# A change to a kernel

A Trainium2 kernel in raw Bass. Each change is traced through the code before it is run; then its result is given, and at the end why.

## The inputs

From the reference program:

~~~python
D_MODEL = 1024
BATCH = 1
SEQ = 256
DEPTH = 2
N_MEM = 256
EPS = 1e-6
ROPE_THETA = 10000.0
ATT_HEADS = 8
ATT_KV_HEADS = 2
ATT_HEAD_DIM = D_MODEL // ATT_HEADS
IDX_HEADS = 4
IDX_DIM = 64
TOPK_MAX = 256
Q_BLOCK = 128
GDN_HEADS = 8
GDN_DK = 128
GDN_DV = 128
CONV_K = 4
CHUNK = 64
XATT_HEADS = 4
XATT_HEAD_DIM = D_MODEL // XATT_HEADS
FF_DIM = -(-8 * D_MODEL // (3 * 256)) * 256
A_Q = ATT_HEADS * ATT_HEAD_DIM
A_KV = ATT_KV_HEADS * ATT_HEAD_DIM
I_Q = IDX_HEADS * IDX_DIM
I_K = IDX_DIM
I_W = IDX_HEADS
B_QK = GDN_HEADS * GDN_DK
B_V = GDN_HEADS * GDN_DV
B_QKV = 2 * B_QK + B_V
B_A = GDN_HEADS
B_B = GDN_HEADS
G_A = A_Q
G_B = B_V
IN_SPLITS = (A_Q, A_KV, A_KV, I_Q, I_K, I_W, B_QKV, B_A, B_B, G_A, G_B)
IN_COLS = A_Q + 2 * A_KV + I_Q + I_K + I_W + B_QKV + B_A + B_B + G_A + G_B
kernel_name = "hybrid_dsa_gdn_parallel_block"
_drawn_inputs = setup_inputs
def setup_inputs(seed: int = 0) -> dict:
    key = jax.random.key(seed)
    ks = jax.random.split(key, 24)
    f32 = jnp.float32
    def dense(k, shape, fan_in):
        return jax.random.normal(k, shape, f32) * (fan_in ** -0.5)
    def gain(k):
        return 1.0 + 0.02 * jax.random.normal(k, (DEPTH, D_MODEL), f32)
    x = jax.random.normal(ks[0], (BATCH, SEQ, D_MODEL), f32)
    mem = jax.random.normal(ks[1], (BATCH, N_MEM, D_MODEL), f32)
    offsets = jax.random.randint(ks[2], (BATCH, 1), 0, 1024, dtype=jnp.int32)
    positions = offsets + jnp.arange(SEQ, dtype=jnp.int32)[None, :]
    dt = jnp.exp(jax.random.uniform(ks[6], (DEPTH, GDN_HEADS), f32,
                                    jnp.log(0.001), jnp.log(0.1)))
    return {
        "x": x,
        "mem": mem,
        "positions": positions,
        "norm_mix_pre": gain(ks[3]),
        "w_in": dense(ks[4], (DEPTH, D_MODEL, IN_COLS), D_MODEL),
        "conv_w": 0.5 * jax.random.normal(ks[5], (DEPTH, CONV_K, B_QKV), f32),
        "a_log": jnp.log(jax.random.uniform(ks[7], (DEPTH, GDN_HEADS), f32, 1.0, 16.0)),
        "dt_bias": dt + jnp.log(-jnp.expm1(-dt)),
        "gdn_norm": 1.0 + 0.02 * jax.random.normal(ks[8], (DEPTH, GDN_DV), f32),
        "w_out": dense(ks[9], (DEPTH, A_Q, D_MODEL), A_Q),
        "norm_mix_post": gain(ks[10]),
        "norm_x_pre": gain(ks[11]),
        "norm_mem": gain(ks[12]),
        "w_xq": dense(ks[13], (DEPTH, D_MODEL, D_MODEL), D_MODEL),
        "w_xkv": dense(ks[14], (DEPTH, D_MODEL, 2 * D_MODEL), D_MODEL),
        "w_xo": dense(ks[15], (DEPTH, D_MODEL, D_MODEL), D_MODEL),
        "norm_x_post": gain(ks[16]),
        "norm_ffn_pre": gain(ks[17]),
        "w_gu": dense(ks[18], (DEPTH, D_MODEL, 2 * FF_DIM), D_MODEL),
        "w_down": dense(ks[19], (DEPTH, FF_DIM, D_MODEL), FF_DIM),
        "norm_ffn_post": gain(ks[20]),
    }
def setup_inputs(seed=0):
    import zlib
    import numpy as np
    out = dict(_drawn_inputs(seed))
    spreads = {}
    factors = {'norm_x_pre': 3.009, 'norm_x_post': 2.948, 'norm_ffn_post': 3.622}
    for name, (base, spread) in spreads.items():
        noise = np.random.default_rng([zlib.crc32(name.encode()), seed]).standard_normal(out[name].shape)
        drawn = base * np.exp(spread * noise) if base else spread * noise
        out[name] = __import__('jax').numpy.asarray(drawn.astype(out[name].dtype))
    for name, factor in factors.items():
        out[name] = (out[name] * factor).astype(out[name].dtype)
    return out
~~~

## The kernel

This version passes the check below. Parts that the changes do not touch are left out, as marked.

~~~python
from contextlib import ExitStack
import numpy as np
import concourse.bass as bass
from concourse import mybir
ALU = mybir.AluOpType
ACT = mybir.ActivationFunctionType
AX_X = mybir.AxisListType.X
F32 = mybir.dt.float32
F32R = mybir.dt.float32r
BF16 = mybir.dt.bfloat16
I32 = mybir.dt.int32
P = 128
D = 1024
KT = D // P
S = 256
TILES = S // P
DEPTH = 2
EPS = 1e-6
THETA = 10000.0
HEADS, KV_HEADS, DH = 8, 2, 128
# ... lines 21 to 23 left out
G_HEADS = 8
# ... lines 25 to 45 left out
HALVES = 2 * len(STREAM)
RING = 3
# ... lines 48 to 59 stand in the diff
PI = 3.141592653589793
TWO_PI_1 = 6.28125
# ... lines 62 to 65 left out
ROUND = 12582912.0
SBUF_START, SBUF_END = 16512, 229312
# ... lines 68 to 73 stand in the diff
        self.plan, self.sem, self.name, self.before, self.count = plan, sem, name, before, 0
    def mark(self, what):
        self.count += 1
        self.plan.marks[self.name, what] = self.count
        self.plan.totals[self.name] = max(self.count, self.plan.totals.get(self.name, 0))
# ... lines 79 to 85 stand in the diff
            start = top[0] if at is None else places[at.name] + 4 * skip
            t = nc.alloc_sbuf_tensor_at(f"sb_{name}", [P, cols], dt, offset=start, align_bytes=32)
# ... lines 88 to 93 left out
        def steps(name, before=0):
            return Steps(plan, ctx.enter_context(nc.semaphore(name)), name, before)
        def sem(name):
            return ctx.enter_context(nc.semaphore(name))
# ... lines 98 to 103 left out
        vx_t = sb("vx", D * TILES)
        rope_t = sb("rope_tables", 4 * S)
        const_t = sb("const", N_CONST)
# ... lines 107 to 111 left out
        y_t = sb("y", D * TILES)
        gates_t = sb("gates", 2 * D * TILES)
        conv_t = sb("conv", 3 * D * TILES)
        th_t = sb("th", 1024)
        sq_t = sb("sq", 1024)
        decay_t = sb("decay", 2048)
        attn_t = sb("attn", 2048)
        m_t = sb("m", 2048)
        ra_t = sb("region_a", 2048)
# ... lines 121 to 133 left out
        psum = ctx.enter_context(nc.psum_tensor("psum", [P, 8, 512], F32))
# ... lines 135 to 143 left out
        vx = vx_t[:, :].rearrange("p (c d) -> p c d", c=TILES)
        rope = rope_t[:, :].rearrange("p (w t) -> p w t", w=4)
# ... lines 146 to 152 stand in the diff
        neghalf = const_t[:, C_NEGHALF:C_NEGHALF + 16]
        ident_b = constb_t[:, 0:P]
        decay_bias = constb_t[:, P:5 * P]
        gates = gates_t[:, :].rearrange("p (k t) -> p k t", t=S)
        conv = conv_t[:, :].rearrange("p (k t) -> p k t", t=S)
# ... lines 158 to 160 left out
        decay, attn, m_up = grp(decay_t), grp(attn_t), grp(m_t)
# ... lines 162 to 168 left out
        t_up = grp(ra_t)
# ... lines 170 to 172 left out
        p0 = y_t[:, 0:1024].rearrange("p (h s) -> p h s", h=HEADS)
        pt1 = rc_t[:, :].rearrange("p (h t) -> p h t", h=HEADS)
# ... lines 175 to 180 stand in the diff
        o_tok = grp(m_t)
        kT = kd_t[:, :].rearrange("p (g t) -> p g t", g=KV_HEADS)
# ... lines 183 to 192 left out
        ss, rs = tiny(2), tiny(2)
# ... lines 194 to 201 left out
        ss_kq = tiny(32).rearrange("p (c b) -> p c b", c=TILES)
        rk, v_scale, d_k, m_scale, o_eps, k_scale0 = two(), two(), two(), two(), two(), tiny(8)
# ... lines 204 to 210 left out
        consts_loaded, masks_loaded, x_loaded, pos_loaded = (sem(f"{n}_loaded") for n in ("consts", "masks", "x", "pos"))
# ... lines 212 to 223 left out
        pe_gdn = steps("pe_gdn")
# ... lines 225 to 228 left out
        act_gate = steps("act_gate")
        act_conv = steps("act_conv")
        act_att = steps("act_att")
        act_gdn = steps("act_gdn")
# ... lines 233 to 237 left out
        dve_conv = steps("dve_conv")
        dve_att = steps("dve_att")
        dve_gdn = steps("dve_gdn")
        dve_ff = steps("dve_ff")
        pool_norm = steps("pool_norm")
        x_ready = sem("x_ready")
        table = sem("table")
# ... lines 245 to 250 stand in the diff
        def tap(k, block):
            col = R_CONV + 24 * k + block
            return param_t[:, col:col + 1]
        def junk(c):
            return (sq_t, th_t)[c][:, :]
# ... lines 256 to 260 left out
        def heads(ap, m):
            return ap.unsqueeze(1).broadcast_to([P, m, ap.shape[-1]])
        def even(t, s):
            return t.rearrange("p h (b w c) -> p (h b) w c", w=2, c=s)[:, :, 0, :]
        def highs(act, layer, done, upto):
            for n in range(done[0], min(upto, HALVES + RING)):
# ... lines 267 to 269 left out
                nc.scalar.activation(high[:, k, :], raw[:, k, :], ACT.Copy).then_inc(high_ready, 1)
                done[0] = n + 1
        def lows(eng, layer, done, upto, places):
            for n in range(done[0], min(upto, HALVES + RING)):
                k = n % RING
                if k in places:
# ... lines 276 to 281 stand in the diff
            eng.wait_ge(*act_part.at(layer, ("y", j)))
            eng.tensor_tensor(flat(y_parts[1][:, 2 * j:2 * j + 2, :]), flat(y[:, 2 * j:2 * j + 2, :]),
                              flat(y_parts[0][:, 2 * j:2 * j + 2, :]).bitcast(F32), ALU.subtract).then_inc(done.sem, done.mark(("y_low", j)))
        block = ctx.enter_context(nc.Block())
        @block.sync
        def _(sp):
            sp.dma_start(mem_block(kx_t)[:, 0, :], mem_in[0:P]).then_inc(mem_loaded[0], 16)
            sp.dma_start(const_t[:, 0:N_FIRST], consts[:, 0:N_FIRST]).then_inc(consts_loaded, 16)
            sp.dma_start(mem_block(kx_t)[:, 1, :], mem_in[P:S]).then_inc(mem_loaded[1], 16)
            sp.dma_start(y_t[:, 0:S].bitcast(I32), pos_in.broadcast_to([P, S])).then_inc(pos_loaded, 16)
            for k in range(RING):
                sp.dma_start(raw[:, k, :], weights[k]).then_inc(raw_loaded[k], 16)
            sp.dma_start(x, x_in.rearrange("(c p) d -> p c d", p=P)).then_inc(x_loaded, 16)
            sp.dma_start(const_t[:, N_FIRST:], consts[:, N_FIRST:]).then_inc(masks_loaded, 16)
            sp.dma_start(constb_t[:, :], consts_b).then_inc(masks_loaded, 16)
# ... lines 297 to 306 left out
        def _(pe):
# ... lines 308 to 316 left out
            with pe.Fori(0, DEPTH) as layer:
                last = {}
                turn = [0]
                used = [0]
                def mark(done, what):
                    plan.after[what] = used[0]
                    return done.mark(what)
                def claim(what, reader, banks=range(7)):
                    b = min(banks, key=lambda b: ((b - turn[0]) % 8))
                    turn[0] = (b + 1) % 8
                    if b in last:
                        pe.wait_ge(*last[b][0].at(layer, last[b][1]))
                    last[b] = reader
                    plan.banks[what] = b
                    return psum[:, b, :]
# ... lines 332 to 347 left out
                def wide(key, act, reader, banks=range(7)):
                    o = claim(key, reader, banks)
                    for b in range(2):
                        mm = wide_half(o[:, b * S:(b + 1) * S], HALF_AT[key] + b, act)
                        mm.then_inc(slots.sem, mark(slots, key if b else (key, "first")))
# ... lines 353 to 362 left out
                        mm.then_inc(slots.sem, mark(slots, (part, i) if b else ((part, i), "first")))
# ... lines 364 to 391 left out
                for b in range(2):
# ... lines 393 to 399 left out
                    mm.then_inc(slots.sem, mark(slots, ("v", 0) if b else ("v", "first")))
# ... lines 401 to 403 left out
                for c in range(TILES):
                    keys = (c + 1) * P
                    for odd in range(2):
                        what = ("logits", c, odd)
                        o = claim(what, (act_att, what))
# ... lines 409 to 411 left out
                                           ik[lo:lo + 64, 0:keys], start=True, stop=True)
                        mm.then_inc(pe_idx.sem, mark(pe_idx, what))
# ... lines 414 to 420 stand in the diff
                        what = ("decay", c, hh)
                        o = claim(what, (act_gdn, what))
                        pe.matmul(o, ident_b, decay_bias, start=True, stop=False, skip_group_check=True)
                        for hd in range(4):
                            mm = pe.matmul(o[:, hd * P:(hd + 1) * P], g_after[:, c, 4 * hh + hd, :], upto,
                                           start=False, stop=(hd == 3), skip_group_check=True)
                        mm.then_inc(pe_gdn.sem, mark(pe_gdn, what))
                pe.matmul(misc[:, 32:40], after, g_tok[:, 0, :], start=True, stop=True)
                pe.matmul(misc[:, 40:48], upto, g_tok[:, 1, :], start=True, stop=True)\
# ... lines 430 to 435 stand in the diff
                                           sq[:, j % 2, b * S + c * P:b * S + (c + 1) * P], one, start=True, stop=True)
                    mm.then_inc(pe_gdn.sem, mark(pe_gdn, ("squares", j)))
                for i in range(4):
                    wide(("bk", i), h, (dve_conv, ("tap", 0, i)))
                    if i == 3:
                        pe.wait_ge(*act_gdn.at(layer, "e_cum"))
                        squares(0)
                for c in range(TILES):
# ... lines 444 to 446 left out
                    for j in range(HEADS // n_h):
                        what = ("scores", c, j)
                        o = claim(what, (act_att, what))
                        for i in range(n_h):
                            hd = n_h * j + i
# ... lines 452 to 459 left out
                for j in range(HEADS // 2):
                    what = ("pt0", j)
                    o = claim(what, (act_att, what))
                    pe.wait_ge(*dve_att.at(layer, ("p", 0, j // 2)))
                    pe.wait_ge(*dve_att.at(layer, ("p", 1, j)))
# ... lines 465 to 468 left out
                for j in range(HEADS // 4):
                    what = ("pt1", j)
                    o = claim(what, (act_att, what))
                    for i in range(4):
                        tr = pe.transpose(o[:, i * P:(i + 1) * P], p1[:, 4 * j + i, P:S], ident)
                    tr.then_inc(pe_att.sem, mark(pe_att, what))
                for i in range(4):
# ... lines 476 to 500 stand in the diff
                    mm = pe.matmul(o2[:, :, P:S], v_tok[:, 1, grp_kv * DH:(grp_kv + 1) * DH], pt1[:, 2 * j:2 * j + 2, :],
# ... lines 502 to 511 stand in the diff
                        tr = pe.transpose(o[:, i * P:(i + 1) * P], conv[:, 16 + 4 * hh + i, c * P:(c + 1) * P], ident)
# ... lines 513 to 526 stand in the diff
                for s in LEVELS:
                    for g in range(4):
                        what = ("mt", s, g)
                        o = claim(what, (dve_gdn, what))
                        if s == LEVELS[0]:
                            pe.wait_ge(*act_gdn.at(layer, ("t_low", 1, g)))
# ... lines 533 to 537 left out
                        mm.then_inc(pe_gdn.sem, mark(pe_gdn, what))
                    for g in range(4):
# ... lines 540 to 542 left out
                        if s != LEVELS[0]:
                            pe.wait_ge(*act_gdn.at(layer, ("t_up", s // 2, g)))
# ... lines 545 to 578 left out
                for g in range(2):
# ... lines 580 to 582 left out
                    for i in range(4):
                        hd = 4 * g + i
# ... lines 585 to 588 left out
                for g in range(2):
                    what = ("qs", g)
                    o = claim(what, (dve_gdn, what))
                    for i in range(4):
                        hd = 4 * g + i
# ... lines 594 to 602 left out
                for j in range(G_HEADS // 2):
# ... lines 604 to 608 left out
                    for i in range(2):
                        hd = 2 * j + i
# ... lines 611 to 622 left out
                banks = y_banks("out")
# ... lines 624 to 635 left out
                for c in range(TILES):
                    for j in range(2):
# ... lines 638 to 640 left out
                        for i in range(2):
                            hd = 2 * j + i
# ... lines 643 to 664 left out
                banks = y_banks("xo")
# ... lines 666 to 671 left out
                def down(i):
                    pe.wait_ge(*dve_part.at(layer, ("ff_low", i)))
                    for k in range(2):
# ... lines 675 to 681 left out
                        mm.then_inc(slots.sem, mark(slots, ("down", i) if k else (("down", i), "first")))
# ... lines 683 to 691 left out
        def _(act):
            act.dma_start(param_t[:, :], params[0]).then_inc(param_loaded, 16)
            act.dma_start(pre_gain_t[:, :], pre_gains[0:1, :].broadcast_to([P, D])).then_inc(pre_loaded, 16)
# ... lines 695 to 700 stand in the diff
                c, half = j // 2, j % 2
                act.wait_ge(mem_pe, j + 1)
                nc.scalar.activation(mem_feat[:, 4 * half:4 * half + 4, c * P:(c + 1) * P],
                                     psum[:, j, :].rearrange("p (k t) -> p k t", k=4), ACT.Copy).then_inc(mem_act, 1)
            def mem_highs(half):
                for k in range(4 * half, 4 * half + 4):
                    ins = nc.scalar.activation(mem_gain[0][:, k, :], mem_feat[:, k, :], ACT.Copy, scale=param_t[:, R_MEM + k:R_MEM + k + 1])
                ins.then_inc(mem_high_ready, 1)
# ... lines 709 to 717 left out
            with act.Fori(0, DEPTH) as layer:
                done = [RING]
                high_parts = lambda upto: highs(act, layer, done, upto)
                def square_x(which, c):
                    nc.scalar.activation(xn[:, c, :], x[:, c, :], ACT.Square, scale=D ** -0.5, accum_out=ss[:, c:c + 1])\
                        .then_inc(act_norm.sem, act_norm.mark(("ss", which, c)))
# ... lines 724 to 818 left out
                def conv_last_tap(j):
# ... lines 820 to 822 left out
                    for b in range(2):
                        nc.scalar.activation(conv[:, 2 * j + b, :], bank(key)[:, b * S:(b + 1) * S], ACT.Copy,
                                             scale=tap(3, 2 * j + b)).then_inc(act_conv.sem, act_conv.mark(("conv", j, b)))
# ... lines 826 to 837 left out
                def conv_step(j):
                    if j < 12:
                        conv_last_tap(j)
                    if 1 <= j <= 12:
                        conv_tanh(j - 1)
                    if 2 <= j < 10:
                        conv_square(j - 2)
                for j in range(4):
                    conv_step(j)
                for c in range(TILES):
                    keys, n_h = (c + 1) * P, 4 // (c + 1)
                    for j in range(HEADS // n_h):
                        high_parts(ahead(("scores", c, j), 3))
                        act.wait_ge(*dve_att.at(layer, ("max", c, j)))
                        for i in range(n_h):
                            hd = n_h * j + i
                            ins = nc.scalar.activation((p0, p1)[c][:, hd, :], bank(("scores", c, j))[:, i * keys:(i + 1) * keys], ACT.Exp,
                                                       bias=nmx[:, c, hd:hd + 1], scale=DH ** -0.5, accum_out=psumr[:, c, hd:hd + 1])
                        ins.then_inc(act_att.sem, act_att.mark(("scores", c, j)))
                for j in range(4, 8):
                    conv_step(j)
                for j in range(HEADS // 2):
# ... lines 860 to 867 stand in the diff
                    nc.scalar.activation(flat(gates[:, block0 + 2 * i:block0 + 2 * i + 2, :]), bank((part, i)), ACT.Tanh, scale=0.5)\
# ... lines 869 to 883 stand in the diff
                for g in range(4):
                    copy(flat(o_tok[:, g, :, :]), bank(("o", g)), pe_gdn, ("o", g), act_gdn, ("o", g))
# ... lines 886 to 888 left out
                    else:
                        act.wait_ge(*act_gdn.at(layer, ("o", g)))
                        act.wait_ge(*dve_gdn.at(layer, ("rhs", 2 + g)))
                    nc.scalar.activation(th[:, g % 2, :], flat(o_tok[:, g, :, :]), ACT.Square).then_inc(act_gdn.sem, act_gdn.mark(("o_sq", g)))
# ... lines 893 to 904 left out
                for c in range(TILES):
                    for j in range(2):
                        high_parts(ahead(("xs", c, j), 3))
                        act.wait_ge(*dve_att.at(layer, ("xmax", c, j)))
                        for i in range(2):
                            hd = 2 * j + i
                            ins = nc.scalar.activation(px[:, c, hd, :], bank(("xs", c, j))[:, i * S:(i + 1) * S], ACT.Exp,
# ... lines 912 to 923 left out
                for i in range(FF_SLOTS):
                    high_parts(ahead(("gate", i), 3))
                    act.wait_ge(*slots.at(layer, ("gate", i)))
                    if i >= 2:
                        act.wait_ge(*dve_ff.at(layer, ("silu", i - 2)))
                    nc.scalar.activation(th[:, i % 2, :], bank(("gate", i)), ACT.Tanh, scale=0.5).then_inc(act_ff.sem, act_ff.mark(("tanh", i)))
# ... lines 930 to 935 left out
                    if i in (3, 4):
                        if i == 3:
                            act.wait_ge(param_loaded, 16 * (layer + 2))
                        mem_highs(i - 3)
                post_and_pre_norm("ffn", "down", None, None)
            act.wait_ge(param_loaded, 16 * (DEPTH + 1))
            act.wait_ge(pre_loaded, 16 * (3 * DEPTH + 1))
# ... lines 943 to 948 stand in the diff
                nc.gpsimd.tensor_tensor(rs[:, c:c + 1], ss[:, c:c + 1], eps_col, ALU.add).then_inc(mem_pool, 1)
                pool.wait_ge(mem_pool, 2 * c + 1)
                nc.gpsimd.tensor_tensor(rs[:, c:c + 1], rs[:, c:c + 1], neghalf[:, 0:1], ALU.pow).then_inc(mem_pool, 1)
            lows(nc.gpsimd, 0, [0], RING, range(VECTOR_SPLITS))
            with pool.Fori(0, DEPTH) as layer:
                done = [RING]
                low_parts = lambda upto: lows(nc.gpsimd, layer, done, upto, range(VECTOR_SPLITS))
                def rsqrt(sums, r, ready, what, name, more=eps_col):
                    pool.wait_ge(*ready.at(layer, what))
                    nc.gpsimd.tensor_tensor(r, sums, more, ALU.add).then_inc(pool_norm.sem, pool_norm.mark(("mean", name)))
# ... lines 959 to 965 left out
                def postnorm(part, product):
# ... lines 967 to 972 left out
                    for c in range(TILES):
                        low_parts(ahead(product, 2 if part == "mix" else 1))
                        if product != "down":
                            pool.wait_ge(*pool_norm.at(layer, ("half", part, c)))
# ... lines 977 to 984 stand in the diff
                    c, hh = g // 2, g % 2
                    o = oscale[:, c, 4 * hh:4 * hh + 4]
                    low_parts(ahead(("o", g), 2))
# ... lines 988 to 1002 left out
        def _(dve):
# ... lines 1004 to 1025 left out
            def mem_lows(half, count):
                dve.wait_ge(mem_high_ready, count)
                for k in range(4 * half, 4 * half + 4):
                    ins = V.scalar_tensor_tensor(out=mem_gain[1][:, k, :], in0=mem_feat[:, k, :], scalar=param_t[:, R_MEM + k:R_MEM + k + 1],
# ... lines 1030 to 1045 left out
            with dve.Fori(0, DEPTH) as layer:
                done = [RING]
                low_parts = lambda upto: lows(V, layer, done, upto, range(VECTOR_SPLITS, RING))
                def link(ins, done, name):
                    ins.then_inc(done.sem, done.mark(name))
                    dve.wait_ge(*done.at(layer, name))
# ... lines 1052 to 1065 left out
                def postnorm(part, product, row, final=False):
# ... lines 1067 to 1077 left out
                    for c in range(TILES):
# ... lines 1079 to 1083 left out
                        ins = V.scalar_tensor_tensor(out=x[:, c, :], in0=xn[:, c, :], scalar=rs2[:, c:c + 1], in1=x[:, c, :],
# ... lines 1085 to 1091 left out
                def rotate(what, key, out, blocks, cos, half, name, buf):
                    src = bank(key)[:, 0:blocks * S].rearrange("p (b t) -> p b t", b=blocks)
                    tmp = rope_tmp[:, buf, 0:blocks * S].rearrange("p (b t) -> p b t", b=blocks)
# ... lines 1095 to 1174 left out
                        .then_inc(dve_conv.sem, dve_conv.mark(("silu", j)))
                def conv_step(j):
                    if j < 12:
                        conv_taps(j)
                    if j >= 1:
                        conv_silu(j - 1)
                def row_max(scores, c, h0, n_h, scale, name):
                    link(V.tensor_reduce(mx[:, c, h0:h0 + n_h], scores, AX_X, ALU.max), dve_att, ("mx", name))
                    V.tensor_scalar(nmx[:, c, h0:h0 + n_h], mx[:, c, h0:h0 + n_h], -scale, None, ALU.mult)\
                        .then_inc(dve_att.sem, dve_att.mark(name))
                def normalise(pr, c, h0, n_h, name):
                    link(V.reciprocal(pinv[:, c, h0:h0 + n_h], psumr[:, c, h0:h0 + n_h]), dve_att, ("inv", name))
                    V.tensor_tensor(pr, pr, cols(pinv[:, c, h0:h0 + n_h], pr.shape[-1]), ALU.mult)\
                        .then_inc(dve_att.sem, dve_att.mark(name))
                for j in range(4):
                    conv_step(j)
                for c in range(TILES):
                    keys, n_h = (c + 1) * P, 4 // (c + 1)
                    for j in range(HEADS // n_h):
                        low_parts(ahead(("scores", c, j), 2))
                        dve.wait_ge(*pe_att.at(layer, ("scores", c, j)))
                        row_max(bank(("scores", c, j)).rearrange("p (h s) -> p h s", h=n_h), c, n_h * j, n_h, DH ** -0.5, ("max", c, j))
                for j in range(4, 6):
                    conv_step(j)
                for c in range(TILES):
                    n_h = 4 // (c + 1)
# ... lines 1201 to 1214 stand in the diff
                    .then_inc(dve_gdn.sem, dve_gdn.mark("v_scale"))
# ... lines 1216 to 1237 stand in the diff
                    low_parts(ahead(("att", j), 2))
                    dve.wait_ge(*pe_att.at(layer, ("att", j)))
                    V.scalar_tensor_tensor(out=flat(y[:, 2 * j:2 * j + 2, :]), in0=flat(gates[:, 2 * j:2 * j + 2, :]), scalar=1.0,
                                           in1=bank(("att", j)), op0=ALU.add, op1=ALU.mult).then_inc(dve_att.sem, dve_att.mark(("att", j)))
                def by_head(out, what, scale, name):
                    low_parts(ahead(what, 2))
                    dve.wait_ge(*pe_gdn.at(layer, what))
# ... lines 1245 to 1250 left out
                for n, s in enumerate(LEVELS):
                    level_mask = const_t[:, C_LEVEL + 64 * n:C_LEVEL + 64 * (n + 1)]
                    for g in range(4):
                        low_parts(ahead(("mt", s, g), 2))
                        dve.wait_ge(*pe_gdn.at(layer, ("mt", s, g)))
                        V.tensor_tensor(prod[:, g, :, :], bank(("mt", s, g))[:, 0:256].rearrange("p (h n) -> p h n", h=4),
                                        heads(level_mask, 4), ALU.mult).then_inc(dve_gdn.sem, dve_gdn.mark(("mt", s, g)))
# ... lines 1258 to 1274 left out
                def o_norm(g):
                    c, hh = g // 2, g % 2
# ... lines 1277 to 1279 left out
                for g in range(4):
                    c, hh = g // 2, g % 2
# ... lines 1282 to 1346 left out
def constants():
    i = np.arange(P)
    c = np.zeros((P, N_CONST), np.float32)
# ... lines 1350 to 1356 stand in the diff
        c[:, C_LEVEL + 64 * n:C_LEVEL + 64 * (n + 1)] = i[:, None] // s == k[None, :] // s + 1
    for col, sgn, d in ((C_INV_A, C_SGN_A, DH), (C_INV_I, C_SGN_I, IDX_DIM)):
# ... lines 1359 to 1368 left out
def lay_out(inputs):
# ... lines 1370 to 1373 left out
    for layer in range(DEPTH):
        w_in = w["w_in"][layer]
        part = lambda name: w_in[:, COL[name]:COL[name] + SIZES[name]]
# ... lines 1377 to 1397 left out
    params = np.zeros((DEPTH + 1, P, N_PARAM), np.float32)
    for layer in range(DEPTH):
# ... lines 1400 to 1408 left out
    for layer in range(DEPTH):
# ... lines 1410 to 1414 left out
def kernel(**inputs):
    import concourse.bacc as bacc
    from concourse.bass_utils import run_bass_kernel_spmd
    weights, params, pre, post = lay_out(inputs)
    consts, consts_b = constants()
    arrays = {"x": np.asarray(inputs["x"])[0], "mem": np.asarray(inputs["mem"])[0], "positions": np.asarray(inputs["positions"]),
              "weights": weights, "params": params, "pre_gains": pre, "post_gains": post, "consts": consts, "consts_b": consts_b}
    plan = Plan()
# ... lines 1423 to 1428 stand in the diff
    r = run_bass_kernel_spmd(nc, [arrays], core_ids=[0])
    return r.results[0]["out"][None]
~~~

## The check

Each version is built for the chip and then run in the instruction-level simulator with its race detector on. The run must end, and the outputs must be finite and agree with the reference within bounds. A version can fail by a data race, a semaphore race, a deadlock, NaN or inf, wrong values, a read of memory that it has not written, or a refusal by the build. The simulator fills memory that was never written with NaN and refuses most reads of bytes that still belong to an earlier tile. The race detector takes semaphore waits and drains, with what follows from them, as order. Queue order serves between TensorE's matmuls and transposes, except in the row-tile case below; on another engine it does not order a compute instruction's write after an earlier compute instruction's read, whatever the distance. It also counts as data races, when nothing orders them, two engines on one PSUM bank and 32-partition quadrant, reads included; two matmuls from different row tiles of one tiling mode into one bank and quadrant; and two Pool instructions in which different Q7 cores both read or both write the same 16 partitions, the cores being counted from each operand's start partition. A wait on an engine's compute instruction covers its earlier compute instructions. Most reads of SBUF or PSUM bytes last written under another tensor's name are refused, padding included.

## Change 1, to the kernel above

~~~diff
--- before.py
+++ after.py
@@ -48,12 +48,16 @@
 VECTOR_SPLITS = 2
 assert HALVES % RING == 0
 HALF_AT = {key: 2 * n for n, key in enumerate(STREAM)}
-LEVELS = (2, 4, 8, 16, 32, 64)
+BLOCK = 32
+BLOCKS = P // BLOCK
+MATS = TILES * G_HEADS
+SOLVERS = MATS * BLOCKS
+LEVELS = (32, 64)
 C_IDENT = 0
 C_INV_A = P
 C_INV_I, C_SGN_A, C_SGN_I, C_ONE, C_EPS, C_NEGHALF = (C_INV_A + n for n in range(1, 7))
 N_FIRST = C_NEGHALF + 16
-C_AFTER, C_UPTO, C_MASK1, C_IDXBIAS, C_LEVEL = (N_FIRST + n * P for n in range(5))
+C_AFTER, C_UPTO, C_IDXBIAS, C_LEVEL = (N_FIRST + n * P for n in range(4))
 N_CONST = C_LEVEL + 64 * len(LEVELS)
 R_CONV, R_MEM, R_GDN, R_DT, R_ALOG = 0, 96, 104, 105, 113
 N_PARAM = 121
@@ -68,6 +72,7 @@
 class Plan:
     def __init__(self):
         self.marks, self.totals, self.banks = {}, {}, {}
+        self.held = {}
         self.after = {}
 class Steps:
     def __init__(self, plan, sem, name, before=0):
@@ -79,7 +84,7 @@
         return 1
     def at(self, layer, what):
         return self.sem, self.before + layer * self.plan.totals.get(self.name, 1) + self.plan.marks.get((self.name, what), 1)
-def program(nc, plan, x_in, mem_in, pos_in, weights, params, pre_gains, post_gains, consts, consts_b, out):
+def program(nc, plan, x_in, mem_in, pos_in, weights, params, pre_gains, post_gains, consts, consts_b, m_dram, t_dram, out):
     with ExitStack() as ctx:
         top = [SBUF_START]
         def sb(name, cols, dt=F32, at=None, skip=0):
@@ -146,7 +151,6 @@
         ident = const_t[:, C_IDENT:C_IDENT + P]
         after = const_t[:, C_AFTER:C_AFTER + P]
         upto = const_t[:, C_UPTO:C_UPTO + P]
-        mask1 = const_t[:, C_MASK1:C_MASK1 + P]
         idx_bias = const_t[:, C_IDXBIAS:C_IDXBIAS + P]
         one = const_t[:, C_ONE:C_ONE + 1]
         eps_col = const_t[:, C_EPS:C_EPS + 1]
@@ -175,6 +179,12 @@
         prod = rc_t[:, :].rearrange("p (g h n) -> p g h n", g=4, h=4)
         g_after = vx_t[:, :].rearrange("p (c h n) -> p c h n", c=TILES, h=G_HEADS)
         rhs = grp(vx_t)
+        m_block = vx_t[0:SOLVERS, 1024:2048].rearrange("p (j i) -> p j i", j=BLOCK)
+        t_block = sq_t[0:SOLVERS, :].rearrange("p (j i) -> p j i", j=BLOCK)
+        t_psum = psum[0:SOLVERS, 5:7, :].rearrange("p b (j i) -> p (b j) i", i=BLOCK)
+        t_diagonal = psum[0:SOLVERS, 5:7, :].rearrange("p b n -> p (b n)")[:, 0::BLOCK + 1]
+        ss_psum = psum[:, 7, 0:32].rearrange("p (c b) -> p c b", c=TILES)
+        t_tmp = y_t[0:SOLVERS, 1024:1280]
         v_new = grp(decay_t)
         k_dec = h_t[:, 0:1024].rearrange("p (h n) -> p h n", h=G_HEADS)
         state = h_t[:, 1024:2048].rearrange("p (h n) -> p h n", h=G_HEADS)
@@ -245,6 +255,8 @@
         pool_gdn = steps("pool_gdn")
         pool_part = steps("pool_part")
         pre_loaded = sem("pre_loaded")
+        t_cleared, m_stored, m_gathered, t_scattered, t_loaded = (sem(n) for n in ("t_cleared", "m_stored", "m_gathered", "t_scattered", "t_loaded"))
+        zeros_ready = sem("zeros_ready")
         def bank(what):
             return psum[:, plan.banks.get(what, 0), :]
         angles = y_t[:, 2 * S:6 * S].rearrange("p (w t) -> p w t", w=4)
@@ -276,6 +288,8 @@
                     eng.wait_ge(high_ready, layer * HALVES + n + 1)
                     eng.tensor_tensor(low[:, k, :], raw[:, k, :], high[:, k, :].bitcast(F32), ALU.subtract).then_inc(low_ready[k], 1)
                 done[0] = n + 1
+        def diagonal(dram, b):
+            return bass.AP(dram.tensor, b * BLOCK * (MATS * P + 1), [[P, MATS], [MATS * P, BLOCK], [1, BLOCK]])
         def ahead(what, extra):
             return plan.after.get(what, 0) + extra
         def y_low(eng, layer, done, j):
@@ -414,7 +428,20 @@
                 for i in range(1, 4):
                     wide(("q", i), h, (dve_rope, ("q", i)))
                 misc = psum[:, 7, :]
-                last[7] = (dve_gdn, "ss")
+                last[7] = (dve_gdn, "ss_q")
+                def hold(what, banks, reader):
+                    plan.held[what] = [last[b] for b in banks]
+                    for b in banks:
+                        last[b] = reader
+                def gram(kind, g, other, banks):
+                    c, hh = g // 2, g % 2
+                    what = (kind, g)
+                    o = claim(what, (dve_gdn, what), banks)
+                    for i in range(4):
+                        hd = 4 * hh + i
+                        mm = pe.matmul(o[:, i * P:(i + 1) * P], conv[:, hd, c * P:(c + 1) * P],
+                                       conv[:, other + hd, c * P:(c + 1) * P], start=True, stop=True)
+                    mm.then_inc(pe_gdn.sem, mark(pe_gdn, what))
                 for c in range(TILES):
                     pe.wait_ge(*dve_gate.at(layer, ("g_after", c)))
                     for hh in range(2):
@@ -430,6 +457,8 @@
                     .then_inc(pe_gdn.sem, mark(pe_gdn, "g_sums"))
                 def squares(j):
                     pe.wait_ge(*act_conv.at(layer, ("sq", j)))
+                    if j == 4:
+                        pe.wait_ge(*dve_gdn.at(layer, "ss_k"))
                     for b in range(2):
                         for c in range(TILES):
                             mm = pe.matmul(misc[:, 16 * c + 2 * j + b:16 * c + 2 * j + b + 1],
@@ -476,25 +505,22 @@
                     wide(("bv", i), h, (dve_conv, ("tap", 0, 8 + i)))
                     if i < 3:
                         squares(5 + i)
+                    if i < 2:
+                        pe.wait_ge(*dve_conv.at(layer, ("silu", 3)))
+                        for g in (2 * i, 2 * i + 1):
+                            gram("kk", g, 0, range(7))
+                hold("t_block", (5, 6), (act_gdn, "t_block"))
+                beside = range(5)
+                pe.wait_ge(*dve_conv.at(layer, ("silu", 7)))
                 for g in range(4):
-                    c, hh = g // 2, g % 2
-                    if g == 0:
-                        pe.wait_ge(*dve_conv.at(layer, ("silu", 7)))
-                    for kind, other in (("kk", 0), ("kq", 8)):
-                        what = (kind, g)
-                        o = claim(what, (dve_gdn, what))
-                        for i in range(4):
-                            hd = 4 * hh + i
-                            mm = pe.matmul(o[:, i * P:(i + 1) * P], conv[:, hd, c * P:(c + 1) * P],
-                                           conv[:, other + hd, c * P:(c + 1) * P], start=True, stop=True)
-                        mm.then_inc(pe_gdn.sem, mark(pe_gdn, what))
-                    wide(("ga", g), h, (act_gate, ("ga", g)))
+                    gram("kq", g, 8, beside)
+                    wide(("ga", g), h, (act_gate, ("ga", g)), beside)
                 pe.wait_ge(*act_att.at(layer, ("pt1", 1)))
                 pe.wait_ge(*act_copy.at(layer, "v"))
                 for j in range(HEADS // 2):
                     what = ("att", j)
                     grp_kv = 2 * j // (HEADS // KV_HEADS)
-                    o = claim(what, (dve_att, what))
+                    o = claim(what, (dve_att, what), beside)
                     pe.matmul(o, v_tok[:, 0, grp_kv * DH:(grp_kv + 1) * DH], pt0[:, 2 * j:2 * j + 2, :],
                               start=True, stop=False, skip_group_check=True)
                     o2 = o.rearrange("p (h t) -> p h t", h=2)
@@ -502,10 +528,10 @@
                                    start=False, stop=True, skip_group_check=True)
                     mm.then_inc(pe_att.sem, mark(pe_att, what))
                 for g in range(4):
-                    wide(("gb", g), h, (act_gate, ("gb", g)))
+                    wide(("gb", g), h, (act_gate, ("gb", g)), beside)
                     c, hh = g // 2, g % 2
                     what = ("v_tok", g)
-                    o = claim(what, (dve_gdn, what))
+                    o = claim(what, (dve_gdn, what), beside)
                     if g == 0:
                         pe.wait_ge(*dve_conv.at(layer, ("silu", 11)))
                     for i in range(4):
@@ -513,14 +539,14 @@
                     tr.then_inc(pe_gdn.sem, mark(pe_gdn, what))
                 for hh in range(2):
                     what = ("k_tok", hh)
-                    o = claim(what, (dve_gdn, what))
+                    o = claim(what, (dve_gdn, what), beside)
                     for i in range(4):
                         tr = pe.transpose(o[:, i * P:(i + 1) * P], conv[:, 4 * hh + i, 0:P], ident)
                     tr.then_inc(pe_gdn.sem, mark(pe_gdn, what))
+                pe.wait_ge(t_loaded, 16 * layer + 16)
                 for g in range(4):
                     what = ("t_low", 1, g)
                     o = claim(what, (act_gdn, what))
-                    pe.wait_ge(*dve_gdn.at(layer, ("t_up", g)))
                     for i in range(4):
                         tr = pe.transpose(o[:, i * P:(i + 1) * P], t_up[:, g, i, :], ident)
                     tr.then_inc(pe_gdn.sem, mark(pe_gdn, what))
@@ -695,6 +721,8 @@
             for c in range(TILES):
                 act.wait_ge(mem_loaded[c], 16)
                 nc.scalar.activation(xn[:, c, :], mem_block(kx_t)[:, c, :], ACT.Square, scale=D ** -0.5, accum_out=ss[:, c:c + 1]).then_inc(mem_act, 1)
+            act.wait_ge(zeros_ready, 1)
+            act.dma_start(t_dram, attn_t[:, :]).then_inc(t_cleared, 16)
             first = [0]
             highs(act, 0, first, 1)
             for j in range(4):
@@ -860,8 +888,16 @@
                     copy(flat(pt0[:, 2 * j:2 * j + 2, :]), bank(("pt0", j)), pe_att, ("pt0", j), act_att, ("pt0", j))
                 for j in range(HEADS // 4):
                     copy(flat(pt1[:, 4 * j:4 * j + 4, :]), bank(("pt1", j)), pe_att, ("pt1", j), act_att, ("pt1", j))
-                for j in range(8, 13):
+                for j in range(8, 11):
                     conv_step(j)
+                act.wait_ge(*dve_gdn.at(layer, ("kk", 3)))
+                act.dma_start(m_dram, m_t[:, :]).then_inc(m_stored, 16)
+                conv_step(11)
+                act.wait_ge(m_stored, 16 * layer + 16)
+                act.wait_ge(*pe_gdn.at(layer, ("decay", 1, 1)))
+                for b in range(BLOCKS):
+                    act.dma_start(m_block[b * MATS:(b + 1) * MATS], diagonal(m_dram, b)).then_inc(m_gathered, 16)
+                conv_step(12)
                 def gate(part, i, block0):
                     high_parts(ahead((part, i), 3))
                     act.wait_ge(*slots.at(layer, (part, i)))
@@ -869,15 +905,25 @@
                         .then_inc(act_gate.sem, act_gate.mark((part, i)))
                 for i in range(4):
                     gate("ga", i, 0)
+                high_parts(ahead(("gb", 0), 1))
+                act.wait_ge(*dve_gdn.at(layer, "t_block"))
+                nc.scalar.activation(t_block, t_psum, ACT.Copy).then_inc(act_gdn.sem, act_gdn.mark("t_block"))
+                act.wait_ge(*act_gdn.at(layer, "t_block"))
+                act.wait_ge(t_cleared, 16)
+                for b in range(BLOCKS):
+                    act.dma_start(diagonal(t_dram, b), t_block[b * MATS:(b + 1) * MATS]).then_inc(t_scattered, 16)
                 for i in range(4):
                     gate("gb", i, 8)
+                    if i == 1:
+                        act.wait_ge(t_scattered, 16 * BLOCKS * (layer + 1))
+                        act.dma_start(ra_t[:, :], t_dram).then_inc(t_loaded, 16)
                 for g in range(4):
                     copy(flat(t_low[:, g, :, :]), bank(("t_low", 1, g)), pe_gdn, ("t_low", 1, g), act_gdn, ("t_low", 1, g))
                 for s in LEVELS:
                     for g in range(4):
                         copy(flat(t_up[:, g, :, :]), bank(("t_up", s, g)), pe_gdn, ("t_up", s, g), act_gdn, ("t_up", s, g))
-                    if s in (8, 16):
-                        mem_highs(s // 16)
+                    if s in LEVELS:
+                        mem_highs(s // 64)
                 load_gain(0)
                 for g in range(2):
                     copy(flat(state[:, 4 * g:4 * g + 4, :]), bank(("state", g)), pe_gdn, ("state", g), act_gdn, ("state", g))
@@ -943,6 +989,7 @@
             act.wait_ge(gain_loaded, 16 * 3 * DEPTH)
         @block.gpsimd
         def _(pool):
+            nc.gpsimd.memset(attn_t[:, :], 0.0).then_inc(zeros_ready, 1)
             pool.wait_ge(consts_loaded, 16)
             for c in range(TILES):
                 pool.wait_ge(mem_act, c + 1)
@@ -977,8 +1024,8 @@
                         rsqrt(ss2[:, c:c + 1], rs2[:, c:c + 1], act_norm, ("ss2", part, c), ("post", part, c),
                               eps_col if product == "down" else more[:, c:c + 1])
                 prenorm("mix")
-                low_parts(ahead(("kk", 0), 3))
-                pool.wait_ge(*dve_gdn.at(layer, "ss"))
+                low_parts(ahead(("squares", 3), 2))
+                pool.wait_ge(*dve_gdn.at(layer, "ss_k"))
                 nc.gpsimd.tensor_tensor(rk, ss_kq[:, :, 0:8], neghalf.rearrange("p (c h) -> p c h", c=TILES), ALU.pow)\
                     .then_inc(pool_gdn.sem, pool_gdn.mark("rk"))
                 for g in range(4):
@@ -1201,14 +1248,11 @@
                     for j in range(HEADS // n_h):
                         dve.wait_ge(*act_att.at(layer, ("scores", c, j)))
                         normalise((p0, p1)[c][:, n_h * j:n_h * (j + 1), :], c, n_h * j, n_h, ("p", c, j))
-                for j in range(6, 11):
-                    conv_step(j)
-                low_parts(ahead(("squares", 7), 2))
-                dve.wait_ge(*pe_gdn.at(layer, ("squares", 7)))
-                link(V.tensor_scalar(ss_kq, psum[:, 7, 0:32].rearrange("p (c b) -> p c b", c=TILES), 4 * EPS, None, ALU.add), dve_gdn, "ss")
-                for j in range(11, 13):
-                    conv_step(j)
-                V.tensor_scalar(o_eps, ss_kq[:, :, 8:16], DH * EPS, None, ALU.mult).then_inc(dve_gdn.sem, dve_gdn.mark("o_eps"))
+                conv_step(6)
+                low_parts(ahead(("squares", 3), 2))
+                dve.wait_ge(*pe_gdn.at(layer, ("squares", 3)))
+                link(V.tensor_scalar(ss_kq[:, :, 0:8], ss_psum[:, :, 0:8], 4 * EPS, None, ALU.add), dve_gdn, "ss_k")
+                conv_step(7)
                 dve.wait_ge(*pool_gdn.at(layer, "rk"))
                 dve.wait_ge(*act_gdn.at(layer, "e_last"))
                 V.scalar_tensor_tensor(out=v_scale, in0=ss_kq[:, :, 0:8], scalar=0.5, in1=rk, op0=ALU.mult, op1=ALU.mult)\
@@ -1216,22 +1260,48 @@
                 V.tensor_tensor(k_scale0, rk[:, 0, :], e_last, ALU.mult).then_inc(dve_gdn.sem, dve_gdn.mark("k_scale0"))
                 link(V.tensor_tensor(d_k, beta, rk, ALU.mult), dve_gdn, "d_k")
                 link(V.tensor_tensor(m_scale, d_k, rk, ALU.mult), dve_gdn, "m_scale")
+                def gram(kind, g, dst, scale):
+                    c, hh = g // 2, g % 2
+                    low_parts(ahead((kind, g), 2))
+                    dve.wait_ge(*act_gdn.at(layer, ("decay", c, hh)))
+                    dve.wait_ge(*pe_gdn.at(layer, (kind, g)))
+                    for i in range(4):
+                        ins = V.scalar_tensor_tensor(out=dst[:, g, i, :], in0=bank((kind, g))[:, i * P:(i + 1) * P],
+                                                     scalar=scale[:, c, 4 * hh + i:4 * hh + i + 1], in1=decay[:, g, i, :],
+                                                     op0=ALU.mult, op1=ALU.mult)
+                    ins.then_inc(dve_gdn.sem, dve_gdn.mark((kind, g)))
+                for j in (8, 9):
+                    conv_step(j)
+                    for g in (2 * j - 16, 2 * j - 15):
+                        gram("kk", g, m_up, m_scale)
+                conv_step(10)
+                low_parts(ahead(("squares", 7), 2))
+                dve.wait_ge(*pe_gdn.at(layer, ("squares", 7)))
+                link(V.tensor_scalar(ss_kq[:, :, 8:16], ss_psum[:, :, 8:16], 4 * EPS, None, ALU.add), dve_gdn, "ss_q")
+                for j in range(11, 13):
+                    conv_step(j)
+                V.tensor_scalar(o_eps, ss_kq[:, :, 8:16], DH * EPS, None, ALU.mult).then_inc(dve_gdn.sem, dve_gdn.mark("o_eps"))
+                def eliminate(steps):
+                    for k in steps:
+                        n, m = k, BLOCK - 1 - k
+                        rest = t_psum[:, 0:n, k + 1:BLOCK]
+                        tmp = t_tmp[:, 0:n * m].rearrange("p (c i) -> p c i", c=n)
+                        link(V.tensor_tensor(tmp, t_psum[:, 0:n, k:k + 1].broadcast_to([SOLVERS, n, m]),
+                                             m_block[:, k:k + 1, k + 1:BLOCK].broadcast_to([SOLVERS, n, m]), ALU.mult), dve_gdn, ("outer", k))
+                        ins = V.tensor_tensor(rest, rest, tmp, ALU.subtract)
+                        link(ins, dve_gdn, "t_block" if k == BLOCK - 2 else ("rest", k))
                 for g in range(4):
-                    c, hh = g // 2, g % 2
-                    low_parts(ahead(("kk", g), 2))
-                    dve.wait_ge(*act_gdn.at(layer, ("decay", c, hh)))
-                    for kind, dst, scale in (("kk", m_up, m_scale), ("kq", attn, rk)):
-                        low_parts(ahead((kind, g), 2))
-                        dve.wait_ge(*pe_gdn.at(layer, (kind, g)))
-                        for i in range(4):
-                            ins = V.scalar_tensor_tensor(out=dst[:, g, i, :], in0=bank((kind, g))[:, i * P:(i + 1) * P],
-                                                         scalar=scale[:, c, 4 * hh + i:4 * hh + i + 1], in1=decay[:, g, i, :],
-                                                         op0=ALU.mult, op1=ALU.mult)
-                        ins.then_inc(dve_gdn.sem, dve_gdn.mark((kind, g)))
-                    dve.wait_ge(*dve_gdn.at(layer, ("kk", g)))
-                    link(V.tensor_tensor(t_up[:, g, :, :], m_up[:, g, :, :], heads(mask1, 4), ALU.mult), dve_gdn, ("m1", g))
-                    V.scalar_tensor_tensor(out=t_up[:, g, :, :], in0=t_up[:, g, :, :], scalar=-1.0, in1=heads(ident, 4),
-                                           op0=ALU.mult, op1=ALU.add).then_inc(dve_gdn.sem, dve_gdn.mark(("t_up", g)))
+                    gram("kq", g, attn, rk)
+                    if g == 0:
+                        for held in plan.held.get("t_block", []):
+                            dve.wait_ge(*held[0].at(layer, held[1]))
+                        dve.wait_ge(m_gathered, 16 * BLOCKS * (layer + 1))
+                        link(V.tensor_scalar(t_psum, m_block, -1.0, None, ALU.mult), dve_gdn, "t_start")
+                        link(V.memset(t_diagonal, 1.0), dve_gdn, "t_diagonal")
+                    for part in range(2):
+                        low_parts(ahead(("kq", g), 2 + part))
+                        first = 1 + 4 * (2 * g + part)
+                        eliminate(range(first, min(first + 4, BLOCK - 1)))
                 for j in range(HEADS // 2):
                     low_parts(ahead(("ga", j), 2))
                     dve.wait_ge(*act_gate.at(layer, ("ga", j)))
@@ -1350,7 +1420,6 @@
     c[:, C_IDENT:C_IDENT + P] = np.eye(P)
     c[:, C_AFTER:C_AFTER + P] = i[:, None] > i[None, :]
     c[:, C_UPTO:C_UPTO + P] = i[:, None] <= i[None, :]
-    c[:, C_MASK1:C_MASK1 + P] = (i[None, :] == i[:, None] + 1) & (i[:, None] % 2 == 0)
     c[:, C_IDXBIAS:C_IDXBIAS + P] = np.where(i[None, :] > i[:, None], NEG, 0.0)
     for n, s in enumerate(LEVELS):
         k = np.concatenate([np.arange(2 * s * b, 2 * s * b + s) for b in range(P // (2 * s))])
@@ -1423,6 +1492,7 @@
     for _ in range(2):
         nc = bacc.Bacc("TRN2", target_bir_lowering=False, num_devices=1)
         args = [nc.dram_tensor(n, a.shape, mybir.dt.from_np(a.dtype), kind="ExternalInput").ap() for n, a in arrays.items()]
+        args += [nc.dram_tensor(n, (P, MATS * P), F32, kind="Internal").ap() for n in ("m_dram", "t_dram")]
         out = nc.dram_tensor("out", (S, D), F32, kind="ExternalOutput").ap()
         nc.disable_value_cache = True
         program(nc, plan, *args, out)
~~~

### Trace

1. The diff, hunk by hunk.
- Constants: `LEVELS` becomes (32, 64), `MASK1` goes, BLOCK=32, BLOCKS=4, MATS=16, SOLVERS=64.
- `Plan.held` and two DRAM arguments, `m_dram` and `t_dram`, [128, 2048].
- Views: `m_block` (vx_t, partitions 0-63, columns 1024-2047), `t_block` (sq_t), `t_psum` and `t_diagonal` (banks 5, 6), `ss_psum` (bank 7), `t_tmp` (y_t 1024-1279).
- Six semaphores; the `diagonal` access pattern.
- PE: `hold`, `gram`; kk earlier; `squares(4)` waits `ss_k`; kq, ga, att, gb, v_tok, k_tok on banks 0-4; t_low waits `t_loaded`.
- ACT: clears t_dram from attn_t, stores m_t, gathers, copies t_block, scatters, loads ra_t; `mem_highs` placement.
- Pool: memset of attn_t, rk after `ss_k`.
- DVE: ss split in two, kk earlier, 30 elimination steps.
- Host: constants, Internal DRAM tensors.

2. Constants. Four offsets for n in 0..3, then 64 columns for each of two levels, and `constants()` enumerates the same `LEVELS`. `mem_highs(s // 64)` gives half 0 at s=32 and half 1 at s=64. The `mem_lows` calls are in lines left out, so they carry no finding here. PE's `if s != LEVELS[0]` waits on ("t_up", 32) at s=64, which ACT marks.

3. Does `diagonal` stay inside the tensor? Base b·32·2049; steps 128 over 16 matrices, 2048 over 32 rows, 1 over 32 columns. Last element at b=3: 96·2049 + 15·128 + 31·2048 + 31 = 196704+1920+63488+31 = 262143, exactly the last of 262144. On the SBUF side, dim 0 has 16 partitions per b, ending at 63. In bounds.

4. Elimination. k=1 has n=1, m=30; k=15 has n=15, m=16, 240 elements, within the 256 of `t_tmp`; the last range is (29, 31), so k=30 marks "t_block". The recurrence T[j,i] = -M[j,i] - sum T[j,k]M[k,i] is the unit upper inverse. Each instruction has one PSUM tensor input and one SBUF input, both from partition 0, and the subtract writes fp32 into PSUM, which the Trainium skill's PSUM page allows. `link` waits after every step, so DVE's reads after writes, and its writes after reads of `t_tmp`, are ordered. `t_diagonal` takes columns 0, 33, ..., 1023, 32 of them.

5. Can banks 5 and 6 still be in use? `hold` records `last[5]`, `last[6]`; DVE waits on those before "t_start". PE's later claims use `range(5)` until t_low, which comes with reader (act_gdn, "t_block") in `last`. Closed by the claim wait.

6. Bank 7: does PE write while DVE reads `ss_k`? `squares(4)` waits `dve_gdn` "ss_k"; squares 0-3 fill columns 0-7 of each chunk, which is what `ss_psum[:, :, 0:8]` reads. `ss_q` follows squares 7. Ordered.

7. Is there a cycle? DVE runs conv 8, kk0, kk1, conv 9, kk2, kk3, conv 10. ACT runs steps 8, 9, 10, then waits kk3. DVE's conv 9 needs tanh 8, made in ACT step 9; conv 10 needs tanh 9, ACT step 10. PE's kk3 stands after bv 1 and its inputs need only silu 3. ACT then waits "t_block" after all four ga gates, having issued highs up to `ahead(("gb", 0), 1)`, while DVE's last low request is `ahead(("kq", 3), 3)`, which is earlier. No cycle found in the printed lines.

8. DMA counts. m_stored: 16 per layer, waited at 16·layer+16. m_gathered: four DMAs, 64 per layer, waited at 64 and 128. t_scattered the same. t_loaded 16 and 32. Each wait takes the full sum, so no partial count passes for completion.

9. Buffers of the DMAs. The gather writes vx_t after `pe_gdn` decay(1,1), the last printed read of g_after. The scatter reads sq_t after ACT waits its own "t_block" mark. ra_t is loaded after t_scattered, behind all earlier pt1 copies. The m_t store is waited on by ACT before o_tok overwrites it. In layer 1 the scatter into t_dram follows layer 0's load, since PE waited on t_loaded and ACT on PE. These close.

10. That leaves attn_t. Pool: `memset(attn_t[:, :], 0.0)`, zeros_ready 1. ACT: `act.wait_ge(zeros_ready, 1)`, then `act.dma_start(t_dram, attn_t[:, :]).then_inc(t_cleared, 16)`. That DMA reads all of attn_t. The next writer is DVE in layer 0, `gram("kq", g, attn, rk)`. Which wait orders that write after the DMA's read? t_cleared is a new name, and its only wait is `act.wait_ge(t_cleared, 16)`, on ACT, after `act.wait_ge(*dve_gdn.at(layer, "t_block"))`. "t_block" is marked at k=30, in the DVE loop's g=3, after all four kq writes. So that wait follows the writes it would have to precede.

11. Could another chain carry it? `gram` on DVE waits for ACT's decay and PE's kq; neither engine has waited on t_cleared by then. DVE's conv 12 follows ACT's tanh 11, which ACT issues after `act.wait_ge(m_stored, 16 * layer + 16)`. m_stored belongs to a later DMA from the same ACT queue. The Trainium skill's DMA page says that within one queue of one SDMA engine, once a later descriptor completes, earlier ones have finished reading. Both transfers are 128 partitions over 16 engines, so on silicon the read is over by then. But the check counts semaphore waits and drains, and a wait on m_stored is not a wait on t_cleared; the same page says completion is not FIFO per issuing engine. An ACT instruction's completion covers the issue of the DMA, not its landing. Under the stated rules the DMA's read and DVE's write of attn_t stay unordered.

12. Weighing. Arithmetic, counts, banks and the ordering of PE, ACT and DVE hold in the printed lines. The one open place is attn_t in layer 0, read by the clearing DMA and overwritten by kq before any engine waits on t_cleared. It is met on every schedule as a missing edge, whatever the timing. The only thing that could close it is ACT's DMA queue order through m_stored, if the detector grants that. The forecast is a data race on attn_t.

Verdict before the run: it fails with a data race (chance of passing: 36 in 100).

### Result

The version passed the check. It also gave the right result on a Trainium2 chip.

## Why change 1 passed

A near version deadlocked:

~~~text
DeadlockException: Deadlock detected!
simulate(): machine quiescent with 8 timeline(s) still parked — deadlock:
  Core 0: ACT waits for PE, PE waits for ACT.
  The program has branches, so an instruction said to be still to come may never run.
  Core 0: ACT is stuck at I-7903 (Activation, kernel.py:282): slots (Sem121) is 65 and must be >= 66. PE I-203 (Matmult, kernel.py:354) adds 1 on each pass of its loop, and PE is stuck in that loop at I-13980; 161 more instructions would add to it.
[cut]
~~~

From that version to this one:

~~~diff
--- before.py
+++ after.py
@@ -923,6 +923,6 @@
                     for g in range(4):
                         copy(flat(t_up[:, g, :, :]), bank(("t_up", s, g)), pe_gdn, ("t_up", s, g), act_gdn, ("t_up", s, g))
-                    if s in (8, 16):
-                        mem_highs(s // 16)
+                    if s in LEVELS:
+                        mem_highs(s // 64)
                 load_gain(0)
                 for g in range(2):
~~~

In the near version, `if s in (8, 16)` stayed while `LEVELS` had become (32, 64). The test is never true, so the two `mem_highs` calls in that loop vanish, with their `mem_high_ready` increments. In the passing version, `if s in LEVELS` with `s // 64` gives halves 0 and 1.

The message stops ACT at `slots` 65, needing 66, with PE waiting for ACT. By the hunk offsets, kernel.py:282 is the `nc.scalar.activation(high[...]...)` line in `highs`. ACT therefore cannot refill a weight slot until PE has used it, and PE likely waits, directly or through its inputs, for the missing memory halves. The printed part of the message gives PE's stuck instruction only as I-13980, without its line or what it waits for.

The deciding rule comes from the code: a loop test on level values must change with the levels, or the work hung on it disappears.

The attn_t access also holds. ACT waits `act.wait_ge(m_stored, 16 * layer + 16)` before `conv_step(12)`. The m_t store follows the clearing DMA on ACT's queue, both move a 128-partition source, and the Trainium skill's DMA page says the later completion means the earlier read is done. DVE's kq follows conv 12, so it likely inherits that order. No message shows which edge the detector used.

The trace in hindsight. Step 10 is right that no wait on `t_cleared` comes before the kq writes. Steps 11 and 12 went wrong: step 12 took the missing `t_cleared` wait for a missing order and forecast a race that did not occur. Step 11 found the chain that likely closes the place, "m_stored belongs to a later DMA from the same ACT queue", and then discounted it, assuming without support that the detector ignores queue order between DMAs. The skill page it cited supports the order: the two DMAs have the same shape, 128 partitions to 128 DRAM rows, so each of the 16 engines carries a share of both, and the full 16 on `m_stored` covers each engine's earlier reads. The page's warning that completion is not FIFO is about a later DMA on fewer engines.

Step 2 checked `mem_highs(s // 64)` correctly, giving halves 0 and 1, but did not ask what the old test would have done, which is where the near version failed. The `mem_lows` calls, which step 2 could not see, are not a fault in the passing version.

To carry over. When a change alters a loop's list of values, check every test on the loop variable, since work and semaphore increments under a stale test vanish. For two DMAs on one queue, compare the engines they use before calling a wait on the later one no order for the earlier one's read.
